# A change to a kernel

A Trainium2 kernel in raw Bass. Each change is traced through the code before it is run; then its result is given, and at the end why.

## The inputs

From the reference program:

~~~python
D_MODEL = 2048
BATCH = 1
SEQ = 512
DEPTH = 1
HEAD_DIM = 64
ATTN_GROUPS = ((128, 1), (512, 4), (2048, 16))
N_ATTN_GROUPS = len(ATTN_GROUPS)
ATTN_HEADS_PER_GROUP = 8
ATTN_HEADS = N_ATTN_GROUPS * ATTN_HEADS_PER_GROUP
ATTN_WIDTH = ATTN_HEADS * HEAD_DIM
ATTN_OUT_WIDTH = ATTN_HEADS_PER_GROUP * HEAD_DIM
ALIBI_MAX_BIAS = 8.0
RWKV_HEADS = 16
RWKV_WIDTH = RWKV_HEADS * HEAD_DIM
DECAY_LORA = 64
ICLR_LORA = 64
GATE_LORA = 160
N_DIRS = 2
N_BRANCHES = 2
RWKV_IN_WIDTH = 3 * RWKV_WIDTH + DECAY_LORA + ICLR_LORA + GATE_LORA
IN_WIDTH = 3 * ATTN_WIDTH + RWKV_IN_WIDTH + N_BRANCHES * D_MODEL
FFN_HIDDEN = -(-8 * D_MODEL // (3 * 256)) * 256
RMS_EPS = 1e-6
GN_EPS = 64e-5
L2_EPS = 1e-12
NEG_INF = -1e30
kernel_name = 'hybrid_dilated_attn_rwkv7_swiglu'
_drawn_inputs = setup_inputs
def setup_inputs(seed: int = 0) -> dict:
    key = jax.random.key(seed)
    ks = jax.random.split(key, 26)
    f32 = jnp.float32
    def nrm(k, shape, scale):
        return jax.random.normal(k, shape, f32) * scale
    L, C = DEPTH, RWKV_WIDTH
    ramp = jnp.linspace(-6.0, -1.0, C, dtype=f32)
    return {
        'x': nrm(ks[0], (BATCH, SEQ, D_MODEL), 1.0),
        'norm1_w': 1.0 + nrm(ks[1], (L, D_MODEL), 0.05),
        'w_in': nrm(ks[2], (L, D_MODEL, IN_WIDTH), D_MODEL ** -0.5),
        'b_gate': nrm(ks[3], (L, N_BRANCHES, D_MODEL), 0.1),
        'q_norm_w': 1.0 + nrm(ks[4], (L, HEAD_DIM), 0.05),
        'k_norm_w': 1.0 + nrm(ks[5], (L, HEAD_DIM), 0.05),
        'shift_mu_prev': jax.random.uniform(ks[6], (L, RWKV_IN_WIDTH), f32, 0.0, 0.5),
        'shift_mu_next': jax.random.uniform(ks[7], (L, RWKV_IN_WIDTH), f32, 0.0, 0.5),
        'decay_w0': ramp + nrm(ks[8], (L, N_DIRS, C), 0.1),
        'decay_w2': nrm(ks[9], (L, N_DIRS, DECAY_LORA, C), 0.5 * DECAY_LORA ** -0.5),
        'iclr_a0': nrm(ks[10], (L, N_DIRS, C), 0.1),
        'iclr_a2': nrm(ks[11], (L, N_DIRS, ICLR_LORA, C), 0.5 * ICLR_LORA ** -0.5),
        'gate_g2': nrm(ks[12], (L, GATE_LORA, C), GATE_LORA ** -0.5),
        'k_k': 0.85 + nrm(ks[13], (L, C), 0.05),
        'k_a': 1.0 + nrm(ks[14], (L, C), 0.05),
        'r_k': nrm(ks[15], (L, RWKV_HEADS, HEAD_DIM), 0.1),
        'ln_x_w': 1.0 + nrm(ks[16], (L, C), 0.05),
        'ln_x_b': nrm(ks[17], (L, C), 0.02),
        'w_branch_attn': nrm(ks[18], (L, ATTN_OUT_WIDTH, D_MODEL), ATTN_OUT_WIDTH ** -0.5),
        'w_branch_rwkv': nrm(ks[19], (L, C, D_MODEL), C ** -0.5),
        'w_out': nrm(ks[20], (L, D_MODEL, D_MODEL), D_MODEL ** -0.5),
        'norm2_w': 1.0 + nrm(ks[21], (L, D_MODEL), 0.05),
        'w_ffn_gate': nrm(ks[22], (L, D_MODEL, FFN_HIDDEN), D_MODEL ** -0.5),
        'w_ffn_up': nrm(ks[23], (L, D_MODEL, FFN_HIDDEN), D_MODEL ** -0.5),
        'w_ffn_down': nrm(ks[24], (L, FFN_HIDDEN, D_MODEL), FFN_HIDDEN ** -0.5),
    }
def setup_inputs(seed=0):
    import zlib
    import numpy as np
    out = dict(_drawn_inputs(seed))
    spreads = {}
    factors = {'b_gate': 4.112,
     'q_norm_w': 8.0,
     'k_norm_w': 8.0,
     'decay_w2': 4.689,
     'iclr_a0': 4.052,
     'k_k': 4.098,
     'k_a': 2.991,
     'ln_x_w': 3.573,
     'ln_x_b': 8.0}
    for name, (base, spread) in spreads.items():
        noise = np.random.default_rng([zlib.crc32(name.encode()), seed]).standard_normal(out[name].shape)
        drawn = base * np.exp(spread * noise) if base else spread * noise
        out[name] = __import__('jax').numpy.asarray(drawn.astype(out[name].dtype))
    for name, factor in factors.items():
        out[name] = (out[name] * factor).astype(out[name].dtype)
    return out
~~~

## The kernel

This version passes the check below. Parts that the changes do not touch are left out, as marked.

~~~python
from contextlib import ExitStack
import numpy as np
import concourse.bass as bass
from concourse import mybir
F32 = mybir.dt.float32
F32R = mybir.dt.float32r
ALU = mybir.AluOpType
ACT = mybir.ActivationFunctionType
AX = mybir.AxisListType
P = 128
SEQ, D_MODEL = 512, 2048
TT = SEQ // P
KD = D_MODEL // P
HEAD_DIM = 64
ATTN_GROUPS = ((128, 1), (512, 4), (2048, 16))
ATTN_HPG = 8
ATTN_HEADS = 24
ATTN_WIDTH = ATTN_HEADS * HEAD_DIM
RW = 1024
# ... lines 20 to 38 left out
CH = 64
NCH = SEQ // CH
NQ = 4
HALF = 32
PARAMS = {}
# ... lines 44 to 51 left out
N_PARAM_A = PARAMS["w0"][0]
# ... lines 53 to 56 left out
def two_faced(nc, ctx, name, shape):
    with nc.sbuf_tensor(name + "_rounded", shape, F32R) as rounded:
        pass
    return rounded, ctx.enter_context(nc.sbuf_tensor(name + "_plain", shape, F32))
# ... lines 61 to 79 left out
def load_slab(sp, g, n, parts):
    if n.c >= 2:
        sp.wait_ge(g.w_lo_ready, n.count(2))
    at = 0
# ... lines 84 to 98 left out
def products(pe, g, n, ks, bank, hi, lo, start=True, stop=True):
# ... lines 100 to 106 left out
def param(g, name, i=0, n=1):
    at = PARAMS[name][0] + i
    return g.params[:, at:at + n]
# ... lines 110 to 128 left out
def attention_consts(pool, g, consts):
    pool.memset(g.sel[:, :, :], 0.0).then_inc(consts, 1)
    pool.wait_ge(consts, 1)
    pool.affine_select(out=g.sel[:, :, :], in_=g.sel[:, :, :], compare_op=ALU.not_equal, fill=1.0, base=0,
                       pattern=[[-1, ATTN_HPG], [0, HEAD_DIM]], channel_multiplier=1).then_inc(consts, 1)
# ... lines 134 to 160 left out
NUNIT = 2 * 2 * NCH
AHEAD = 4
NSET = AHEAD + 1
# ... lines 164 to 170 left out
HS = SEQ // 2
PE_SLOT = (("x1", "u"), ("ab", "v"), ("lx", "u"), ("ak", "v"), ("x3", "u"), ("ta", "v"), ("tb", "v"), ("qg", "u"),
           ("tk", "v"), ("tv", "v"), ("yh", "u"), ("akv", "v"), ("ts", "u"))
GATE_SHARE = {"ab": 2, "ak": 2, "tb": 3, "tv": 2, "akv": 3, "ts": 4}
DVE_SLOT = (("ab", "v"), ("xadd", "u"), ("ak", "v"), ("decays", "w"), ("qg", "u"), ("operands", "w"), ("state", "u"))
ACT_SLOT = (("x1", "u"), ("wx", "u"), ("ta", "v"), ("tb", "v"), ("ux", "u"), ("tk", "v"), ("tv", "v"),
            ("exps", "w"), ("vbd", "w"), ("st", "u"), ("akv", "v"), ("y", "u"))
SLOTS = range(-AHEAD - 1, NUNIT)
def tiles_before(slot):
    first, last, total = AHEAD + 1, NUNIT - AHEAD, KD * NGATE
# ... lines 181 to 183 left out
    ends = 13 * AHEAD
# ... lines 185 to 202 left out
def bonus_in(slot):
    b, odd = divmod(slot + AHEAD - 1, 2)
    return b if not odd and 0 <= b < 2 * NPAIR else None
def unit_at(slot, which):
    return slot + {"u": 0, "v": AHEAD, "w": AHEAD + 1}[which]
def has_stage(name, n):
    if not 0 <= n < NUNIT:
# ... lines 210 to 220 left out
PE_AT, DVE_AT, ACT_AT = (slot_counts(s) for s in (PE_SLOT, DVE_SLOT, ACT_SLOT))
def phase_scan(nc, g, a, zt, yt, nb, yb):
    w_in = a["w_in"].rearrange("l (k p) n -> (l p) k n", p=P)
    with ExitStack() as ctx:
        sb = lambda n, s, d=F32: ctx.enter_context(nc.sbuf_tensor(n, s, d))
        sem = nc.alloc_semaphore
# ... lines 227 to 232 stand in the diff
        r_in, k_in, kk_in, sw_in, ic_in, v_in = (sb(n, [P, NQ, CH]) for n in ("r_in", "k_in", "kk_in", "sw_in", "ic_in", "v_in"))
        cum, ex, e_inv, b0 = (sb(n, [P, NQ, CH]) for n in ("cum", "ex", "e_inv", "b0"))
        e_in, e_ex = sw_in, ex
        a_bd, b_bd, k_bd, v_bd, ak_bd = (sb(n, [P, NQ, P]) for n in ("a_bd", "b_bd", "k_bd", "v_bd", "ak_bd"))
        n_sb = sb("n_sb", [P, NQ, CH])
        y_sb = sb("y_sb", [P, NQ, CH])
        x1, w_bd, u_bd, qg = (sb(n, [P, NQ, P]) for n in ("x1", "w_bd", "u_bd", "qg"))
        state = [sb(f"state{s}", [P, NQ, P]) for s in S2]
        xar = [sb(f"xar{i}", [P, NQ, 3 * CH]) for i in range(NSET)]
        rb, rk, v_t = ([sb(f"{n}{i}", [P, NQ, P]) for i in range(NSET)] for n in ("rb", "rk", "v_t"))
        low = [sb(f"low{s}", [P, NQ, P]) for s in S2]
        d_bd = [sb(f"d_bd{i}", [P, NQ, P]) for i in range(2)]
# ... lines 245 to 247 left out
        gate = [sb(f"gate{i}", [P, SEQ]) for i in range(2)]
        b_in, bonus = sb("b_in", [P, 5, HS]), sb("bonus", [P, HS])
        made, taken_dve, taken_act = sem("scan_made"), sem("scan_taken_dve"), sem("scan_taken_act")
        zeroed, prep_chain, prep_ready = sem("scan_zeroed"), sem("prep_chain"), sem("prep_ready")
        landed, n_stored, y_stored = sem("in_landed"), sem("n_stored"), sem("y_stored")
        n_landed = [sem(f"n_landed{i}") for i in range(2)]
        inverted, inv_chain = sem("inverted"), sem("inv_chain")
        inv_stored = [sem(f"inv_stored{i}") for i in range(2)]
        d_landed = [sem(f"d_landed{i}") for i in range(2)]
        w_landed = [sem(f"gate_w_landed{i}") for i in range(RING)]
        hi_ready, lo_ready, w_used, gate_taken = sem("gate_hi_ready"), sem("gate_lo_ready"), sem("gate_w_used"), sem("gate_taken")
        gate_stored = [sem(f"gate_stored{i}") for i in range(2)]
        b_landed, b_chain, b_summed, b_ready, b_stored = (sem(n) for n in ("b_landed", "b_chain", "b_summed", "b_ready", "b_stored"))
        N_ZERO = 5 + 2 + 2 + 2
        def place(n):
            it, s = divmod(n, 2)
            h, i = divmod(it, NCH)
            return s, h, (i * CH if s == 0 else SEQ - CH - i * CH)
# ... lines 266 to 269 left out
        def bonus_slot(b):
            return 2 * b - AHEAD + 1
# ... lines 272 to 282 left out
        with nc.Block() as block:
            @block.gpsimd
            def _(pool):
# ... lines 286 to 289 left out
                for it in range(NUNIT // 2):
# ... lines 291 to 296 left out
                    for j in range(HALF - 2, 0, -1):
# ... lines 298 to 303 left out
                        pool.tensor_tensor(m[:, 0:j, j + 1:HALF], m[:, 0:j, j + 1:HALF], st, ALU.add).then_inc(inv_chain, 1)
# ... lines 305 to 308 left out
            def _(sp):
                def load(n):
                    s, h, at = place(n)
                    rows = lambda base: zt[base + h * (NQ * P):base + (h + 1) * (NQ * P), at:at + CH].rearrange("(q p) c -> p q c", p=P)
                    for dst, base in ((sw_in, ROW_SW + s * RW), (kk_in, ROW_KK), (ic_in, ROW_IC + s * RW), (k_in, ROW_RKV + RW),
                                      (r_in, ROW_RKV), (v_in, ROW_RKV + 2 * RW)):
                        sp.dma_start(dst[:, :, :], rows(base)).then_inc(landed, 16)
# ... lines 316 to 321 left out
                def store_gate(c):
                    if c is not None:
                        row = ROW_MIX + (c + EARLY_GATES) * P
                        sp.wait_ge(gate_taken, c + 1)
                        sp.dma_start(zt[row:row + P, :], gate[c % 2][:, :]).then_inc(gate_stored[c % 2], 16)
# ... lines 327 to 329 left out
                for slot in SLOTS:
# ... lines 331 to 333 left out
                    if 0 <= v < NUNIT:
# ... lines 335 to 337 left out
                        if s == 1:
# ... lines 339 to 341 left out
                            for z in S2:
                                src = nb[it % 4, z].rearrange("q (e i) t -> (q e) i t", e=2)
                                for hb in range(2):
                                    at = 8 * (2 * hb + z)
                                    sp.dma_start(blocks[it % 2][at:at + 8, :, :],
                                                 src[:, hb * HALF:(hb + 1) * HALF, hb * HALF:(hb + 1) * HALF]).then_inc(n_landed[it % 2], 16)
                    b = bonus_in(slot - 1)
                    if b is not None:
                        sp.wait_ge(b_ready, b + 1)
                        sp.dma_start(bonus_rows(b, ROW_BONUS), bonus[:, :]).then_inc(b_stored, 16)
                    b = bonus_in(slot + 1)
                    if b is not None:
                        for i, row in enumerate((ROW_RKV, ROW_RKV + RW, ROW_RKV + 2 * RW, ROW_IC, ROW_IC + RW)):
                            sp.dma_start(b_in[:, i, :], bonus_rows(b, row)).then_inc(b_landed, 16)
                    store_gate(slab_done(slot - 1)[0])
                    if slot % 2 and 0 <= slot + 1 < NUNIT:
# ... lines 358 to 361 left out
                        for s in S2:
                            n = 2 * it + s
                            if n >= 2:
                                sp.wait_ge(made, PE_AT["x3", n - 2])
                            else:
                                sp.wait_ge(zeroed, N_ZERO)
                            for hb in range(2):
                                src = yb[it % 2, 8 * (2 * hb + s):8 * (2 * hb + s) + 8, :].rearrange("(q e) (i t) -> e i q t", e=2, t=HALF)
                                for e in range(2):
                                    at = CH * e + HALF * hb
                                    sp.dma_start(d_bd[s][at:at + HALF, :, at:at + HALF], src[e]).then_inc(d_landed[s], 16)
                            for e in range(2):
                                at = CH * e
                                sp.dma_start(low[s][at:at + HALF, :, at + HALF:at + CH],
                                             nb[it % 4, s, :, at:at + HALF, HALF:CH].rearrange("q i t -> i q t")).then_inc(d_landed[s], 16)
                    for h in next_halves(slot + 1)[1:]:
                        weights(h)
                    if 0 <= w < NUNIT - 1:
                        sp.wait_ge(taken_dve, DVE_AT["operands", w])
                        sp.wait_ge(taken_act, ACT_AT["vbd", w])
                        load(w + 1)
                    if 0 <= u < NUNIT:
                        s, h, at = place(u)
# ... lines 385 to 392 stand in the diff
            @block.scalar
            def _(act):
                def compact(dst, src, sem_taken):
                    act.copy(dst[0:CH, :, :], src[0:CH, :, 0:CH])
                    act.copy(dst[CH:P, :, :], src[CH:P, :, CH:P]).then_inc(sem_taken, 1)
                def spread(dst, src, sem_taken):
                    act.copy(dst[0:CH, :, 0:CH], src[0:CH, :, :])
                    act.copy(dst[CH:P, :, CH:P], src[CH:P, :, :]).then_inc(sem_taken, 1)
# ... lines 401 to 406 left out
                def take_gate(c):
# ... lines 408 to 410 left out
                    act.copy(gate[c % 2][:, :], gbank[c % 2][:, :]).then_inc(gate_taken, 1)
                act.wait_ge(zeroed, N_ZERO)
                for slot in SLOTS:
# ... lines 414 to 417 left out
                    for name, which in ACT_SLOT:
# ... lines 419 to 427 left out
                        if name == "x1":
                            act.wait_ge(made, PE_AT["x1", n])
                            act.copy(x1[:, :, :], bank[0][:, :, :]).then_inc(taken_act, 1)
                        elif name == "ta":
                            act.wait_ge(made, PE_AT["ta", n])
                            compact(xar[st][:, :, CH:P], bank[4], taken_act)
                        elif name == "tb":
                            act.wait_ge(made, PE_AT["tb", n])
                            compact(rb[st][:, :, CH:P], bank[5], taken_act)
                        elif name == "wx":
                            act.wait_ge(made, PE_AT["x3", n])
# ... lines 439 to 441 left out
                        elif name == "tk":
                            act.wait_ge(made, PE_AT["tk", n])
                            compact(rk[st][:, :, CH:P], bank[1], taken_act)
                        elif name == "tv":
                            act.wait_ge(made, PE_AT["tv", n])
# ... lines 447 to 453 left out
                        elif name == "vbd":
                            act.wait_ge(landed, 96 * (n + 1))
                            if n >= 1:
                                act.wait_ge(made, PE_AT["tv", n - 1])
# ... lines 458 to 461 left out
                        elif name == "akv":
                            act.wait_ge(made, PE_AT["akv", n])
                            compact(xar[st][:, :, 0:CH], bank[3], taken_act)
                        elif name == "y":
                            act.wait_ge(made, PE_AT["yh", n])
                            if n >= 1:
                                act.wait_ge(y_stored, 16 * n)
                            act.copy(ordered(y_sb, s), bank[0][:, :, 0:CH]).then_inc(taken_act, 1)
                        elif name == "st":
                            act.wait_ge(made, PE_AT["yh", n])
# ... lines 472 to 478 left out
            def _(dve):
# ... lines 480 to 490 left out
                def bonus_terms(b):
# ... lines 492 to 494 left out
                    dve.tensor_tensor(b_in[:, 3, :], b_in[:, 3, :], b_in[:, 4, :], ALU.add).then_inc(b_chain, 1)
                    dve.wait_ge(b_chain, 4 * b + 1)
                    dve.tensor_scalar(b_in[:, 3, :], b_in[:, 3, :], -2.0, par("k_a"), ALU.add, ALU.mult).then_inc(b_chain, 1)
                    dve.wait_ge(b_chain, 4 * b + 2)
                    dve.scalar_tensor_tensor(out=b_in[:, 3, :], in0=b_in[:, 3, :], scalar=2.0, in1=b_in[:, 1, :],
                                             op0=ALU.add, op1=ALU.mult).then_inc(b_chain, 1)
# ... lines 501 to 503 left out
                def bonus_out(b):
# ... lines 505 to 507 left out
                    dve.tensor_tensor(bonus[:, :], b_in[:, 2, :], bonus_bank(bonus_slot(b))[:, 0:HS], ALU.mult).then_inc(b_ready, 1)
                for slot in SLOTS:
# ... lines 510 to 513 left out
                    for name, which in DVE_SLOT:
# ... lines 515 to 527 left out
                        if name == "ab":
                            dve.wait_ge(made, PE_AT["ab", n])
# ... lines 530 to 533 left out
                        elif name == "xadd":
                            dve.wait_ge(made, PE_AT["lx", n])
                            dve.tensor_tensor(xar[st][:, :, 0:P], xar[st][:, :, 0:P], bank[2][:, :, :], ALU.add).then_inc(taken_dve, 1)
                        elif name == "ak":
                            dve.wait_ge(made, PE_AT["ak", n])
# ... lines 539 to 542 left out
                        elif name == "decays":
# ... lines 544 to 547 left out
                            dve.tensor_tensor_scan(flat(cum), g.seg[:, :], sw, 0.0, ALU.mult, ALU.add).then_inc(prep_chain, 1)
# ... lines 549 to 552 left out
                            dve.scalar_tensor_tensor(out=ic_in[:, :, :], in0=ic_in[:, :, :], scalar=-1.0, in1=ka,
                                                     op0=ALU.add, op1=ALU.mult).then_inc(prep_chain, 1)
                            dve.wait_ge(prep_chain, links + 3)
                            dve.scalar_tensor_tensor(out=k_in[:, :, :], in0=ic_in[:, :, :], scalar=1.0, in1=k_in[:, :, :],
                                                     op0=ALU.add, op1=ALU.mult).then_inc(prep_chain, 1)
                        elif name == "qg":
                            dve.wait_ge(made, PE_AT["qg", n])
                            dve.tensor_tensor(qg[:, :, 0:CH], xar[st][:, :, P:3 * CH], bank[2][:, :, 0:CH], ALU.add)
                            dve.tensor_tensor(qg[:, :, CH:P], eyes, bank[2][:, :, CH:P], ALU.add).then_inc(taken_dve, 1)
                        elif name == "operands":
                            dve.wait_ge(taken_act, ACT_AT["exps", n])
                            dve.wait_ge(prep_chain, 4 * n + 4)
                            if n >= 1:
                                dve.wait_ge(made, PE_AT["tv", n - 1])
# ... lines 567 to 581 left out
                        elif name == "state":
                            dve.wait_ge(made, PE_AT["ts", n])
# ... lines 584 to 592 left out
            def _(pe):
# ... lines 594 to 695 left out
                for slot in SLOTS:
                    at, b = tiles_before(slot), bonus_in(slot)
                    c, left = slab_end(slot)
                    for name, which in PE_SLOT:
# ... lines 700 to 705 left out
                        if name in GATE_SHARE:
                            for at in range(at, tiles_after(slot, name)):
                                gate_tile(at, bonuses)
                            at = tiles_after(slot, name)
# ... lines 710 to 723 left out
ATT_PER_PAIR = 6
# ... lines 725 to 731 left out
NLOUT = 4
# ... lines 733 to 832 left out
def phase_project(nc, g, a, xt, zt, oat):
    w_in = a["w_in"].rearrange("l (k p) n -> (l p) k n", p=P)
    NP = ATTN_HPG // 2
    H = ATTN_HPG
    NH = 2 * N_SLOT
    with ExitStack() as ctx:
        sb = lambda n, s, d=F32: ctx.enter_context(nc.sbuf_tensor(n, s, d))
        ps = lambda n, s: ctx.enter_context(nc.psum_tensor(n, s, F32))
        sem = nc.alloc_semaphore
# ... lines 842 to 866 left out
        bank = [ps(f"slab_ps{i}", [P, SEQ]) for i in range(2)]
# ... lines 868 to 884 left out
        made, taken_dve, taken_act, chain = sem("pro_made"), sem("pro_taken_dve"), sem("pro_taken_act"), sem("pro_chain")
# ... lines 886 to 893 left out
        def rows(name, src, n):
            at = PARAMS[name][0]
            t, at = (rows_a, at) if at < N_PARAM_A else (rows_b, at - N_PARAM_A)
# ... lines 897 to 900 left out
        for nm, key in (("mu_prev", "shift_mu_prev"), ("mu_next", "shift_mu_next")):
            rows(nm, a[key][:, 0:26 * P].rearrange("l (k p) -> (l k) p", p=P), 26)
            at = PARAMS[nm][0] + 26
            row_loads.append((rows_a[at:at + 1, 0:32], a[key][:, 26 * P:26 * P + 32]))
        for nm, key in (("qn", "q_norm_w"), ("kn", "k_norm_w")):
            at = PARAMS[nm][0]
# ... lines 907 to 926 left out
        with nc.Block() as block:
            @block.sync
            def _(sp):
# ... lines 930 to 955 left out
                for t in range(TT):
                    sp.dma_start(x_tok[:, t, :], a["x"][0, t * P:(t + 1) * P, :]).then_inc(x_landed[t], 16)
                    if t == 0:
                        sp.wait_ge(zeroed, 2)
                        dst, src = row_loads[0]
# ... lines 961 to 969 left out
                for s in range(N_SLOT + 2):
# ... lines 971 to 982 left out
                    j, at = divmod(s - A0, ATT_PER_PAIR)
# ... lines 984 to 1049 left out
            def _(act):
# ... lines 1051 to 1079 left out
                for s in range(N_SLOT):
                    for name, n in pro_act(s):
# ... lines 1082 to 1125 left out
                        elif name == "job":
                            kind, z, p = LORA_JOBS[n]
                            src, dst = two_banks(sc_ps)[n % 2], lout[:, n % NLOUT, :]
# ... lines 1129 to 1139 left out
            def _(dve):
# ... lines 1141 to 1202 left out
                for s in range(N_SLOT + 1):
                    for name, n in pro_dve(s):
                        if name in ("shift", "take"):
# ... lines 1206 to 1226 left out
                            dve.scalar_tensor_tensor(out=o[r, 0:SEQ - 1], in0=src[r, 1:SEQ], scalar=param(g, "mu_next", ti)[r, :],
                                                     in1=o[r, 0:SEQ - 1], op0=ALU.mult, op1=ALU.add).then_inc(taken_dve, 1)
                        elif name == "floor":
                            dve.wait_ge(made, PE_DONE["heads", n])
# ... lines 1231 to 1233 left out
                            if n < A0:
                                dve.tensor_scalar(floor[:, :], heads_ps[:, :], 1.0 / HEAD_DIM, RMS_EPS, ALU.mult, ALU.add).then_inc(taken_dve, 1)
# ... lines 1236 to 1252 left out
                        elif name == "soft":
                            j, gr, e = att_unit(n)
                            nk, h = 2 * P if gr == 0 else P, 2 * j + e
                            dve.wait_ge(made, PE_DONE["scores", n])
# ... lines 1257 to 1267 left out
                        elif name == "file":
                            j, gr, e = att_unit(n)
                            r = slice(64 * e, 64 * e + 64)
                            dve.wait_ge(made, PE_DONE["sum", n])
# ... lines 1272 to 1278 left out
                        elif name == "rows":
                            dve.wait_ge(made, PE_DONE["turn_rows", n])
# ... lines 1281 to 1301 left out
                        elif name == "weigh":
                            j, gr = divmod(n, 3)
                            u = [u_all[i][:, j, :] for i in range(3)]
                            dve.wait_ge(made, PE_DONE["spread", n])
# ... lines 1306 to 1313 left out
            def _(pe):
# ... lines 1315 to 1364 left out
                for s in range(1, N_SLOT):
                    k = 0
                    for name, n, tiles in pro_pe(s):
# ... lines 1368 to 1405 left out
                        elif name == "turn_v0":
# ... lines 1407 to 1409 left out
                            for b, st in enumerate(vstarts(0)):
# ... lines 1411 to 1447 left out
                        if ins is not None:
                            ins.then_inc(made, 1)
# ... lines 1450 to 1454 left out
def phase_output(nc, g, a, zt, yt, xt, oat, out):
# ... lines 1456 to 1461 left out
    KA, KB = ATTN_HPG * HEAD_DIM // P, RW // P
# ... lines 1463 to 1466 left out
    with ExitStack() as ctx:
        sem = nc.alloc_semaphore
        bank = [ctx.enter_context(nc.psum_tensor(f"f_bank{i}", [P, SEQ], F32)) for i in range(8)]
        hid, plain = two_faced(nc, ctx, "hid", [P, 2 * HB, SEQ])
        hid_hi, hid_lo = hid[:, 0:HB, :], hid[:, HB:2 * HB, :]
        part = plain[:, 0:KD, :]
# ... lines 1473 to 1479 stand in the diff
        to_heads = plain[:, KD + 4, 0:2 * NP * NP].rearrange("p (q h) -> p q h", h=2 * NP)
        from_heads = plain[0:2 * NP, KD + 2:KD + 4, :].rearrange("h a n -> h (a n)").rearrange("h (q c) -> h q c", c=P)
        sq_sum, small, gate_f, t_sb = (g.after_oa[:, i, :] for i in range(4))
        sq = [g.after_oa[:, 4 + i, :] for i in range(2)]
        diag = [g.after_oa[:, 6 + i, :] for i in range(2)]
# ... lines 1485 to 1490 left out
        (merged_ready, mhi_ready, mlo_ready, part_ready, gated, mix_used, x2_ready, sq_ready, sq_added, sq_summed, s_ready, root, chain,
         h2hi_ready, h2lo_ready, diag_ready, spread, scaled, upped, sig_ready, gs_ready, hid_ready, hhi_ready, hlo_ready, turned, staged) = (sem("f_" + n) for n in (
# ... lines 1493 to 1495 left out
        z_landed = [sem(f"f_z_landed{i}") for i in range(4)]
        zb_landed = [sem(f"f_zb_landed{i}") for i in range(NP)]
        dg_ready, lifted, bg_ready = sem("g_dg_ready"), sem("g_lifted"), sem("g_bg_ready")
        xin_landed = [sem(f"f_xin_landed{i}") for i in range(2)]
        out_stored = sem("f_out_stored")
        (w_ready, mean_made, d_ready, gsq_ready, var_made, gs_done, groot, gchain, gy_ready, bc_made, gn_chain, go_ready, ohi_ready,
         olo_ready, sel_ready, part_done) = (sem("g_" + n) for n in (
             "w_ready", "mean_made", "d_ready", "sq_ready", "var_made", "s_ready", "root", "chain", "y_ready", "bc_made", "gn_chain",
             "o_ready", "ohi_ready", "olo_ready", "sel_ready", "part_done"))
        y_landed = [sem(f"y_landed{i}") for i in range(4)]
        gate_landed, bonus_landed = sem("gate_landed"), sem("bonus_landed")
        oa_landed, oa_high, oa_ready, mix_ready = sem("oa_landed"), sem("oa_high"), sem("oa_ready"), sem("f_mix_ready")
# ... lines 1508 to 1527 left out
        with nc.Block() as block:
            @block.sync
            def _(sp):
                def branch_load(load):
                    m = next(x for x in range(2 * KD) if branch_place(x)[0] == load)
                    of, k = branch_place(m)[1], branch_place(m)[3]
                    w, n0 = (w_a, m * P) if m < SB else (w_b, (m - SB) * P)
                    if load >= 2:
                        sp.wait_ge(g.w_lo_ready, branch_used(m))
# ... lines 1537 to 1544 stand in the diff
                                 ).then_inc(z_landed[i], 16)
                def zb_load(p):
                    sp.wait_ge(go_ready, p + 1)
# ... lines 1548 to 1557 stand in the diff
                sp.dma_start(bonus, zt[ROW_BONUS:ROW_BONUS + RW, :].rearrange("(q p) n -> p q n", p=P)).then_inc(bonus_landed, 16)
                branch_load(1)
                for i in range(1, 4):
                    za_load(i)
                branch_load(2)
                branch_load(3)
                for p in range(NP):
# ... lines 1565 to 1577 left out
                with sp.Fori(0, NBLK) as b:
                    with sp.Fori(0, HB) as i:
                        for j, w in enumerate((w_g, w_u)):
# ... lines 1581 to 1584 left out
                for n in range(KD):
                    t, q = n % TT, n // TT
                    sp.wait_ge(staged, n + 1)
                    sp.dma_start(out[0, t * P:(t + 1) * P, q * SEQ:(q + 1) * SEQ], plain[:, n, :]).then_inc(out_stored, 16)
                sp.wait_ge(out_stored, 16 * KD)
            @block.tensor
            def _(pe):
                def branch_slab(m):
                    pe.wait_ge(g.w_lo_ready, m + 1)
                    if 4 <= m < SB + 4:
                        pe.wait_ge(part_done, m - 3)
                    elif m >= SB + 4:
                        pe.wait_ge(part_ready, m - SB - 3)
                    hi, lo = (g.oa_hi, g.oa_lo) if m < SB else (g.or_hi, g.or_lo)
                    wh, wl, n = branch_tiles(g.w_hi, m), branch_tiles(g.w_lo, m), branch_place(m)[3]
                    for k in range(n):
                        pe.matmul(bank[m % 4][:, :], wl[:, k, :], hi[:, k, :], start=k == 0, stop=False)
                        pe.matmul(bank[m % 4][:, :], wh[:, k, :], lo[:, k, :], start=False, stop=False)
                        ins = pe.matmul(bank[m % 4][:, :], wh[:, k, :], hi[:, k, :], start=False, stop=k == n - 1)
                    ins.then_inc(g.w_used, 1)
                def mean(p):
# ... lines 1606 to 1622 stand in the diff
                branch_slab(2)
                for p in range(4, NP):
                    variance(p)
                for m in range(3, 7):
                    branch_slab(m)
                pe.wait_ge(gy_ready, 1)
                for p in range(NP):
                    if p >= 2:
                        pe.wait_ge(gn_chain, p - 1)
                    pe.matmul(bank[4 + p % 2][:, :], from_heads[:, p, :], gy, start=True, stop=True).then_inc(bc_made, 1)
                    branch_slab(7 + p)
                branch_slab(15)
                pe.wait_ge(olo_ready, NP)
                for m in range(SB, SO):
                    branch_slab(m)
# ... lines 1638 to 1712 left out
            def _(act):
# ... lines 1714 to 1720 left out
                def gate_a(m):
                    act.wait_ge(z_landed[m // 4], 16)
                    act.activation(part[:, m, :], part[:, m, :], ACT.Sigmoid, bias=param(g, "b_gate", m)).then_inc(mix_ready, 1)
                def open_b(m):
                    act.wait_ge(zb_landed[m % NP], 32)
                    act.activation(gate_b[:, m, :], gate_b[:, m, :], ACT.Sigmoid, bias=param(g, "b_gate", KD + m)).then_inc(mix_ready, 1)
                def square(p):
# ... lines 1728 to 1734 stand in the diff
                    act.activation(bonus[:, p, :], bonus[:, p, :], ACT.Identity, bias=param(g, "lnb", p)).then_inc(lifted, 1)
# ... lines 1736 to 1744 stand in the diff
                    square(p)
                    high_branch(2 + p)
                gate_a(0)
                gate_a(1)
                for p in range(2, 6):
                    square(p)
                gate_a(2)
                for p in range(6, NP):
# ... lines 1753 to 1758 left out
                for p in range(NP):
# ... lines 1760 to 1763 left out
                for p in range(NP):
                    high_branch(9 + p)
                    act.wait_ge(go_ready, p + 1)
                    if p == 0:
                        act.wait_ge(oa_ready, KA)
                    act.copy(g.or_hi[:, p, :], go[p % 2]).then_inc(ohi_ready, 1)
# ... lines 1770 to 1780 left out
                with act.Fori(0, KD // 2 - 1) as i:
                    for j in range(2):
# ... lines 1783 to 1785 left out
                        act.activation(sq[j], one(x2[:, bass.ds(i * 2 + j, 1), :]), ACT.Square).then_inc(sq_ready, 1)
                split_hi(act, g, gate_up(0, 0, 0), KD)
                act.wait_ge(g.w_used, outp(0, KD - 1).count())
                for k in range(KD):
                    act.wait_ge(x2_ready, k + 1)
                    act.activation(act_hi[:, k, :], x2[:, k, :], ACT.Copy, scale=param(g, "norm2", k)).then_inc(h2hi_ready, 1)
                    if k == 3:
                        split_hi(act, g, gate_up(0, 0, 1), KD)
                for j in range(2):
                    act.wait_ge(sq_added, KD - 2)
                    act.activation(sq[j], x2[:, KD - 2 + j, :], ACT.Square).then_inc(sq_ready, 1)
# ... lines 1797 to 1822 left out
            def _(pool):
# ... lines 1824 to 1826 left out
                views = ((to_heads, [[2 * HEAD_DIM, NP], [-HEAD_DIM, 2 * NP]], 1),
                         (from_heads, [[2 * HEAD_DIM, NP], [1, P]], -HEAD_DIM))
# ... lines 1829 to 1832 left out
                for v, pat, chan in views:
                    pool.affine_select(out=v, in_=v, compare_op=ALU.is_ge, fill=0.0, base=HEAD_DIM - 1,
# ... lines 1835 to 1841 left out
                def gated_bonus(p):
# ... lines 1843 to 1845 left out
                    pool.tensor_tensor(bonus[:, p, :], bonus[:, p, :], gate[:, p, :], ALU.mult).then_inc(bg_ready, 1)
# ... lines 1847 to 1851 left out
                for p in range(NP):
# ... lines 1853 to 1855 left out
                for p in range(NP):
                    low_branch(9 + p)
                    pool.wait_ge(ohi_ready, p + 1)
                    pool.tensor_tensor(g.or_lo[:, p, :], go[p % 2], g.or_hi[:, p, :].bitcast(F32), ALU.subtract).then_inc(olo_ready, 1)
# ... lines 1860 to 1889 left out
                        for j in range(2):
                            split_lo(pool, g, down(b, i, j), HB)
            @block.vector
            def _(dve):
                def gate_attn(m):
                    dve.wait_ge(g.w_used, m + 1)
# ... lines 1896 to 1913 stand in the diff
                    ins.then_inc(gchain, 1)
                    glinks[0] += 1
                    dve.wait_ge(gchain, glinks[0])
                for p in (0, 1, 2, 3):
                    add(p)
                    if p % 2:
# ... lines 1920 to 1924 left out
                for p in (4, 5, 6, 7):
                    add(p)
# ... lines 1927 to 1936 left out
                dve.wait_ge(var_made, NP)
                dve.tensor_scalar(gs, bank[6][0:2 * NP, :], 1.0 / HEAD_DIM, GN_EPS, ALU.mult, ALU.add).then_inc(gs_done, 1)
# ... lines 1939 to 1943 left out
                glink(dve.tensor_tensor(gt, gy, gy, ALU.mult))
                glink(dve.tensor_tensor(gt, gt, gs, ALU.mult))
                glink(dve.tensor_scalar(gt, gt, -0.5, 1.5, ALU.mult, ALU.add))
                dve.tensor_tensor(gy, gy, gt, ALU.mult).then_inc(gy_ready, 1)
                for m in range(4, 7):
                    gate_attn(m)
# ... lines 1950 to 1961 stand in the diff
                    dve.wait_ge(g.w_used, SB + m + 1)
                    dve.wait_ge(mix_ready, KD + m + 1)
                    if m >= 4:
                        dve.wait_ge(mlo_ready, m - 3)
                    dve.tensor_tensor(merged[m % 4], gate_b[:, m, :], bank[m % 4][:, :], ALU.mult).then_inc(part_ready, 1)
                    dve.wait_ge(part_ready, m + 1)
                    dve.tensor_tensor(merged[m % 4], part[:, m, :], merged[m % 4], ALU.add).then_inc(merged_ready, 1)
                dve.memset(sq_sum, 0.0).then_inc(chain, 1)
                dve.wait_ge(chain, 1)
                with dve.Fori(0, KD // 2 - 1) as i:
                    for j in range(2):
                        dve.wait_ge(g.w_used, outp(i, j).count())
                        dve.wait_ge(xin_landed[j], i * 16 + 16)
                        dve.tensor_tensor(one(x2[:, bass.ds(i * 2 + j, 1), :]), bank[4 + j][:, :], xin[j], ALU.add).then_inc(x2_ready, 1)
                        dve.wait_ge(sq_ready, i * 2 + (j + 1))
                        dve.wait_ge(sq_added, i * 2 + j)
                        dve.tensor_tensor(sq_sum, sq_sum, sq[j], ALU.add).then_inc(sq_added, 1)
                for j in range(2):
                    dve.wait_ge(g.w_used, outp(0, KD - 2 + j).count())
                    dve.wait_ge(xin_landed[j], 16 * (KD // 2))
                    dve.tensor_tensor(x2[:, KD - 2 + j, :], bank[4 + j][:, :], xin[j], ALU.add).then_inc(x2_ready, 1)
                def low(k):
                    dve.wait_ge(h2hi_ready, k + 1)
                    dve.scalar_tensor_tensor(out=act_lo[:, k, :], in0=x2[:, k, :], scalar=param(g, "norm2", k),
# ... lines 1986 to 1988 left out
                for j in range(2):
                    dve.wait_ge(sq_ready, KD - 1 + j)
                    dve.wait_ge(sq_added, KD - 2 + j)
                    dve.tensor_tensor(sq_sum, sq_sum, sq[j], ALU.add).then_inc(sq_added, 1)
                dve.wait_ge(sq_summed, 1)
                dve.tensor_scalar(ms2, bank[4][:, 0:TT], 1.0 / D_MODEL, RMS_EPS, ALU.mult, ALU.add).then_inc(s_ready, 1)
# ... lines 1995 to 2006 left out
                with dve.Fori(0, NBLK) as b:
# ... lines 2008 to 2022 left out
                    with dve.Fori(0, KD // 2) as i:
                        for j in range(2):
                            dve.wait_ge(g.w_used, down(b, i, j).count())
                            x = one(x2[:, bass.ds(i * 2 + j, 1), :])
                            dve.tensor_tensor(x, x, bank[j][:, :], ALU.add).then_inc(x2_ready, 1)
# ... lines 2028 to 2030 left out
def build(nc, a, out):
    g = Shared()
    with ExitStack() as ctx:
        zt = nc.dram_tensor("zt", [ROW_END, SEQ], F32, kind="Internal").ap()
        yt = nc.dram_tensor("yt", [2, RW, SEQ], F32, kind="Internal").ap()
# ... lines 2036 to 2038 left out
        sb = lambda n, s, d=F32: ctx.enter_context(nc.sbuf_tensor(n, s, d))
        g.ident = sb("ident", [P, P])
        g.head_ones = sb("head_ones", [P, P])
# ... lines 2042 to 2067 left out
        act, g.act_plain = two_faced(nc, ctx, "act", [P, 2 * KD, SEQ])
# ... lines 2069 to 2088 left out
~~~

## The check

Each version is built for the chip and then run in the instruction-level simulator with its race detector on. The run must end, and the outputs must be finite and agree with the reference within bounds. A version can fail by a data race, a semaphore race, a deadlock, NaN or inf, wrong values, a read of memory that it has not written, or a refusal by the build. The simulator fills memory that was never written with NaN and refuses most reads of bytes that still belong to an earlier tile.

## Change 1, to the kernel above

~~~diff
--- before.py
+++ after.py
@@ -227,6 +227,10 @@
         S2 = range(2)
         bank = [ctx.enter_context(nc.psum_tensor(f"sbank{b}", [P, NQ, P], F32)) for b in range(6)]
         gbank = [ctx.enter_context(nc.psum_tensor(f"gbank{b}", [P, SEQ], F32)) for b in range(2)]
+        with ExitStack() as early:
+            early.enter_context(nc.sbuf_tensor("before_y", [P, 9 * CH], F32))
+            y_early = early.enter_context(nc.sbuf_tensor("y_early", [P, 2 * NQ, SEQ], F32))
+        y_loaded = sem("y_loaded")
         ends = sb("g_ends", [P, ROW_BYTES // 2 // (4 * NQ), NQ])
         g_end = [ends[:, i, :] for i in range(NSET + 1)]
         w_lo, w_raw, w_hi = g.ring_lo, g.ring_raw, g.ring_hi
@@ -385,8 +389,15 @@
                         sp.wait_ge(taken_act, ACT_AT["y", u])
                         sp.dma_start(yt[s, h * NQ * P:(h + 1) * NQ * P, at:at + CH].rearrange("(q p) c -> p q c", p=P),
                                      y_sb[:, :, :]).then_inc(y_stored, 16)
+                    if u == NUNIT - AHEAD:
+                        sp.wait_ge(made, PE_AT["tv", NUNIT - 1])
+                        sp.wait_ge(y_stored, 16 * (u + 1))
+                        for z in S2:
+                            sp.dma_start(y_early[:, z * NQ:(z + 1) * NQ, :], yt[z, 0:NQ * P, :].rearrange("(q p) n -> p q n", p=P)
+                                         ).then_inc(y_loaded, 16)
                 store_gate(slab_done(NUNIT - 1)[0])
                 sp.wait_ge(y_stored, 16 * NUNIT)
+                sp.wait_ge(y_loaded, 32)
                 sp.wait_ge(b_stored, 16 * 2 * NPAIR)
                 for i in range(2):
                     sp.wait_ge(gate_stored[i], 16 * ((NGATE - i + 1) // 2))
@@ -1473,7 +1484,10 @@
         merged = [plain[:, KD + i, :] for i in range(4)]
         xin = [plain[:, KD + 4 + i, :] for i in range(2)]
         NP = NPAIR
-        wkv, y_back, bonus, gate = (g.act_plain[:, k * NP:(k + 1) * NP, :] for k in range(4))
+        sums, y_back, bonus, gate = (g.act_plain[:, k * NP:(k + 1) * NP, :] for k in range(4))
+        def wkv(p, n=1):
+            at = (p + NQ) % NP
+            return sums[:, at:at + n, :] if n > 1 else sums[:, at, :]
         gate_b = g.act_plain[:, KD:2 * KD, :]
         gsq, go = ([y_back[:, k + i, :] for i in range(2)] for k in (0, 2))
         gs, gy, gt = (y_back[0:2 * NP, k, :] for k in (4, 5, 6))
@@ -1537,8 +1551,8 @@
                     sp.dma_start(g.w_raw[load % 2][:, :, :].rearrange("p (k j) n -> p k (j n)", j=of), w[:, :, n0:n0 + of * P]
                                  ).then_inc(g.w_landed[load % 2], 16)
                 def y_load(q):
-                    for z, dst in enumerate((wkv, y_back)):
-                        sp.dma_start(dst[:, 2 * q:2 * q + 2, :], yt[z, 2 * q * P:(2 * q + 2) * P, :].rearrange("(q p) n -> p q n", p=P)
+                    for z, dst in enumerate((wkv(2 * q, 2), y_back[:, 2 * q:2 * q + 2, :])):
+                        sp.dma_start(dst, yt[z, 2 * q * P:(2 * q + 2) * P, :].rearrange("(q p) n -> p q n", p=P)
                                      ).then_inc(y_landed[q], 16)
                 def za_load(i):
                     sp.dma_start(part[:, 4 * i:4 * i + 4, :], zt[ROW_MIX + 4 * i * P:ROW_MIX + 4 * (i + 1) * P, :].rearrange("(q p) n -> p q n", p=P)
@@ -1548,10 +1562,9 @@
                     for m in (p, NP + p):
                         row = ROW_MIX + D_MODEL + m * P
                         sp.dma_start(gate_b[:, m, :], zt[row:row + P, :]).then_inc(zb_landed[p], 16)
-                y_load(0)
                 branch_load(0)
                 sp.dma_start(oa_f, oat.rearrange("k p n -> p k n")).then_inc(oa_landed, 16)
-                for q in range(1, 4):
+                for q in range(2, 4):
                     y_load(q)
                 za_load(0)
                 sp.dma_start(gate, zt[ROW_GATE:ROW_GATE + RW, :].rearrange("(q p) n -> p q n", p=P)).then_inc(gate_landed, 16)
@@ -1606,17 +1619,19 @@
                     pe.wait_ge(w_ready, p + 1)
                     if p >= 2:
                         pe.wait_ge(d_ready, p - 1)
-                    pe.matmul(bank[4 + p % 2][:, :], g.head_ones[:, :], wkv[:, p, :], start=True, stop=True).then_inc(mean_made, 1)
+                    pe.matmul(bank[4 + p % 2][:, :], g.head_ones[:, :], wkv(p), start=True, stop=True).then_inc(mean_made, 1)
                 def variance(p):
                     pe.wait_ge(gsq_ready, p + 1)
                     pe.matmul(bank[6][0:2 * NP, :], to_heads[:, p, :], gsq[p % 2], start=p == 0, stop=p == NP - 1).then_inc(var_made, 1)
-                for p in range(6):
+                for p in range(4):
                     mean(p)
                 pe.wait_ge(oa_ready, KA)
                 branch_slab(0)
+                mean(4)
+                mean(5)
+                branch_slab(1)
                 mean(6)
                 mean(7)
-                branch_slab(1)
                 pe.wait_ge(sel_ready, 6)
                 for p in range(4):
                     variance(p)
@@ -1728,7 +1743,7 @@
                     act.wait_ge(d_ready, p + 1)
                     if p >= 2:
                         act.wait_ge(var_made, p - 1)
-                    act.activation(gsq[p % 2], wkv[:, p, :], ACT.Square).then_inc(gsq_ready, 1)
+                    act.activation(gsq[p % 2], wkv(p), ACT.Square).then_inc(gsq_ready, 1)
                 def lift(p):
                     if p == 0:
                         act.wait_ge(bonus_landed, 16)
@@ -1736,9 +1751,9 @@
                 def high_merged(m):
                     act.wait_ge(merged_ready, m + 1)
                     act.copy(act_hi[:, m, :], merged[m % 4]).then_inc(mhi_ready, 1)
-                act.wait_ge(oa_landed, 16)
                 for m in range(2):
                     high_branch(m)
+                act.wait_ge(oa_landed, 16)
                 for k in range(KA):
                     act.copy(g.oa_hi[:, k, :], oa_f[:, k, :]).then_inc(oa_high, 1)
                 for p in range(2):
@@ -1896,18 +1911,18 @@
                     dve.wait_ge(mix_ready, m + 1)
                     dve.tensor_tensor(part[:, m, :], part[:, m, :], bank[m % 4][:, :], ALU.mult).then_inc(part_done, 1)
                 def add(p):
-                    if p % 2 == 0:
+                    if p >= NQ and p % 2 == 0:
                         dve.wait_ge(y_landed[p // 2], 32)
-                    dve.tensor_tensor(wkv[:, p, :], wkv[:, p, :], y_back[:, p, :], ALU.add).then_inc(w_ready, 1)
+                    dve.tensor_tensor(wkv(p), wkv(p), y_back[:, p, :], ALU.add).then_inc(w_ready, 1)
                 def centre(p):
                     dve.wait_ge(mean_made, p + 1)
-                    dve.scalar_tensor_tensor(out=wkv[:, p, :], in0=bank[4 + p % 2][:, :], scalar=-1.0 / HEAD_DIM, in1=wkv[:, p, :],
+                    dve.scalar_tensor_tensor(out=wkv(p), in0=bank[4 + p % 2][:, :], scalar=-1.0 / HEAD_DIM, in1=wkv(p),
                                              op0=ALU.mult, op1=ALU.add).then_inc(d_ready, 1)
                 def weigh(p):
                     dve.wait_ge(gsq_ready, p + 1)
                     if p == 0:
                         dve.wait_ge(gate_landed, 16)
-                    dve.scalar_tensor_tensor(out=wkv[:, p, :], in0=wkv[:, p, :], scalar=param(g, "lnw", p), in1=gate[:, p, :],
+                    dve.scalar_tensor_tensor(out=wkv(p), in0=wkv(p), scalar=param(g, "lnw", p), in1=gate[:, p, :],
                                              op0=ALU.mult, op1=ALU.mult).then_inc(dg_ready, 1)
                 glinks = [0]
                 def glink(ins):
@@ -1950,12 +1965,12 @@
                 dve.wait_ge(dg_ready, NP)
                 for p in range(NP):
                     dve.wait_ge(bc_made, p + 1)
-                    dve.tensor_tensor(wkv[:, p, :], wkv[:, p, :], bank[4 + p % 2][:, :], ALU.mult).then_inc(gn_chain, 1)
+                    dve.tensor_tensor(wkv(p), wkv(p), bank[4 + p % 2][:, :], ALU.mult).then_inc(gn_chain, 1)
                     dve.wait_ge(gn_chain, p + 1)
                     dve.wait_ge(bg_ready, p + 1)
                     if p >= 2:
                         dve.wait_ge(olo_ready, p - 1)
-                    dve.tensor_tensor(go[p % 2], wkv[:, p, :], bonus[:, p, :], ALU.add).then_inc(go_ready, 1)
+                    dve.tensor_tensor(go[p % 2], wkv(p), bonus[:, p, :], ALU.add).then_inc(go_ready, 1)
                     gate_attn(7 + p)
                 gate_attn(15)
                 for m in range(KD):
~~~

### Trace

1. The diff, hunk by hunk.
- Hunk 1: allocates `before_y` [P, 576] and `y_early` [P, 8, 512], frees both at once, adds the semaphore `y_loaded`.
- Hunk 2: at `u == NUNIT - AHEAD` the sync queue waits on `made` and `y_stored`, then loads `yt[z, 0:512, :]` into `y_early`. It waits for `y_loaded` 32 at the end.
- Hunk 3: `wkv` becomes `sums`; `wkv(p, n)` rotates the row by `NQ`.
- Hunks 4, 5: `y_load` uses the rotation; `y_load(0)` and `y_load(1)` are dropped.
- Hunk 6: `mean` reads `wkv(p)`; means 4 to 7 and slabs 0, 1 are reordered.
- Hunks 7, 8: `square` reads `wkv(p)`; the `oa_landed` wait moves below `high_branch(0..1)`.
- Hunks 9, 10: `add` waits on `y_landed` only for p ≥ 4; the rest is renaming.

2. Constants. NCH = 8, NUNIT = 32, AHEAD = 4, NQ = 4, SLOTS runs from -5 to 31. The vector loops cover p = 0..7, so NP = 8. `y_early` takes 8·512·4 = 16384 bytes per partition and `before_y` takes 2304. Both are freed before `ends`, so the standing total does not grow.

3. Are the source rows of `yt` complete? `place(n)` gives `it = n // 2`, `h = it // 8`. Units 0..15 have h = 0 and write rows 0:512, both directions, all eight chunks. The new load runs at u = 28. Stores 0..28 have been issued by then, 29 in all, and the wait is `y_stored` ≥ 16·29 = 464, the full count. Later stores have h = 1 and write rows 512:1024, which are disjoint. The source is ordered.

4. Can the new `y_stored` wait be met by different increments? Stores 29 to 31 are issued by the same queue after this wait, so only stores 0..28 can reach 464. `y_loaded` receives two DMAs, and the single wait is for 32, the full sum. No semaphore race arises here.

5. Deadlock? `PE_AT["tv", 31]` belongs to the "v" stage, unit slot + 4, so slot 27. The sync queue is at slot 28 and has already issued every `load`, the last at w = 30, slot 25. Up to `tv` 31 the PE needs nothing issued later than this wait. `y_stored` 464 follows from `taken_act` for y 28, waited just above. Both waits can be met.

6. Which scan tiles does `y_early` overlie? `two_faced` shows that a freed tensor's address goes to the next allocation. So `before_y` starts where `ends` starts and `y_early` starts 2304 bytes later. The size of `ends` depends on `ROW_BYTES`, which is left out, and so is whether the ring tiles sit here. If `ends` fills those 2304 bytes, the 16 KiB cover `r_in` to `v_in` (6 KiB), `cum` to `b0` (4 KiB), and `a_bd`, `b_bd`, `k_bd` (2 KiB each). The sum is exactly 16 KiB, and it ends before `v_bd`. The printed lines do not prove this layout.

7. Are those tiles finished at the load? The last "w" stages (decays, exps, operands, vbd) for unit 31 run in slot 26. In `PE_SLOT` the stages ab, ak, ta, tb, tk of unit 31 come before `tv`, and the Trainium skill, TensorE: Matmul & The Clock Gate, states that matmuls complete in program order. The existing line `dve.wait_ge(made, PE_AT["tv", n - 1])` in "operands" uses the same `tv` count before the block-diagonal operands are rewritten. So `tv` 31 covers the PE readers, and through them the vector and scalar producers. `akv` comes after `tv`; under the layout of step 6 `ak_bd` lies outside the range. No race shows, though the PE bodies are left out.

8. The rotation by hand. `wkv(p)` is `act_plain` row (p + 4) % 8.
- p = 0..3 map to rows 4..7; `y_back[:, 0:4]` is rows 8..11. These are eight contiguous rows of 2 KiB, the shape of `y_early`, with z = 0 first and z = 1 second.
- `y_load(2)`: `wkv(4, 2)` is rows 0:2, `y_back[:, 4:6]` is rows 12:14.
- `y_load(3)`: `wkv(6, 2)` is rows 2:4, `y_back[:, 6:8]` is rows 14:16.
`add(4)` waits `y_landed[2]` 32 and `add(6)` waits `y_landed[3]` 32. Both counts match. No slice wraps past row 8.

9. Who writes `act_plain` rows 4..11 before the first read? `add(0)` now has no wait and executes `dve.tensor_tensor(wkv(p), wkv(p), y_back[:, p, :], ALU.add)`, reading rows 4 and 8 of `g.act_plain`. Before the change `y_load(0)` and `y_load(1)` wrote these heads under that name. Both loads are gone. In the output phase no printed line writes rows 4..11 before `add(0)`: the remaining loads hit rows 0..3, 12..15, `bonus` (16..23) and `gate` (24..31). The only new writer is the DMA into `y_early`, a separate tensor named "y_early".

10. Can `y_early` and `act_plain` be the same bytes? `act_plain` comes from `two_faced(nc, ctx, "act", ...)` in `build`. The design needs rows 4..11 to coincide with `y_early`, so the allocation must be made after the scan tiles are freed, with row 4 landing on the start of `y_early`. The lines that fix the order and the offset are left out. Both cases can be followed.
- The addresses coincide. The bytes were last written as `y_early`, a tile allocated and freed earlier. `add(0)` reads them as `act_plain`, which has not written them. The check refuses most reads of bytes that still belong to an earlier tile.
- The addresses differ. Rows 4..11 then hold what another user left. That is another tile's data, refused in the same way.

11. Does `two_faced` weaken step 10? `g.or_hi[:, p, :].bitcast(F32)` is read under the name that wrote it. The printed uses of `plain` and `act_plain` each write through the plain view before reading it, as the DMAs into `part`, `bonus` and `gate` do. No printed line hands data from a freed tensor to a later one, so nothing printed exempts this read.

12. The PE reorder. `mean(4)` still waits `w_ready` 5 and `d_ready` 3, and `mean(7)` waits `d_ready` 6. Slabs 0 and 1 use banks 0 and 1; the means use banks 4 and 5. `branch_slab(0)` needs `w_lo_ready` 1 and `oa_ready`, which come from the pool and vector engines. The scalar engine does its part for them before `square(0)`; on the vector engine the waits on means 0 to 3 stand in front of `oa_ready`, and the PE issues those means before it waits for `oa_ready`. The vector order between the `centre` calls is partly left out; the PE order only places slab 0 earlier, which adds no cycle.

13. The scalar reorder. The copies from `oa_f` still follow `act.wait_ge(oa_landed, 16)`. By its name and its pairing with `low_branch`, `high_branch` handles branch weights; its body is left out. `branch_load(0)` and `branch_load(1)` are issued by the sync queue without a wait, since only `load >= 2` waits. This step closes on the kept wait.

14. Weighing. The scan-phase waits close in steps 3 to 5. A race on the overlaid scan tiles is possible only if the layout differs from step 6. The read in `add(0)` of `act_plain` rows 4 and 8, with no writer under that name, occurs on every schedule. The forecast is that the simulator refuses that read as bytes still owned by the earlier tile. A pass would need the ownership check to accept the handover between names.

Verdict before the run: it reads memory that it has not written, or goes out of bounds (chance of passing: 27 in 100).

### Result

The version read memory that it had not written, or went out of bounds.

~~~text
RuntimeError: Attempt to read data for sbuf tensor act_plain (id: 141) accessed memory that's potentially conflicting with
  - y_early (line 232, 
~~~

## Why change 1 failed

Another version passed the same check. Against the failing version:

~~~diff
--- before.py
+++ after.py
@@ -229,7 +229,7 @@
         gbank = [ctx.enter_context(nc.psum_tensor(f"gbank{b}", [P, SEQ], F32)) for b in range(2)]
         with ExitStack() as early:
             early.enter_context(nc.sbuf_tensor("before_y", [P, 9 * CH], F32))
-            y_early = early.enter_context(nc.sbuf_tensor("y_early", [P, 2 * NQ, SEQ], F32))
+            y_early = g.y_early = early.enter_context(nc.sbuf_tensor("y_early", [P, 2 * NQ, SEQ], F32))
         y_loaded = sem("y_loaded")
         ends = sb("g_ends", [P, ROW_BYTES // 2 // (4 * NQ), NQ])
         g_end = [ends[:, i, :] for i in range(NSET + 1)]
@@ -1486,8 +1486,10 @@
         NP = NPAIR
         sums, y_back, bonus, gate = (g.act_plain[:, k * NP:(k + 1) * NP, :] for k in range(4))
         def wkv(p, n=1):
-            at = (p + NQ) % NP
-            return sums[:, at:at + n, :] if n > 1 else sums[:, at, :]
+            t, at = (g.y_early, p) if p < NQ else (sums, p - NQ)
+            return t[:, at:at + n, :] if n > 1 else t[:, at, :]
+        def backward(p):
+            return g.y_early[:, NQ + p, :] if p < NQ else y_back[:, p, :]
         gate_b = g.act_plain[:, KD:2 * KD, :]
         gsq, go = ([y_back[:, k + i, :] for i in range(2)] for k in (0, 2))
         gs, gy, gt = (y_back[0:2 * NP, k, :] for k in (4, 5, 6))
@@ -1913,7 +1915,7 @@
                 def add(p):
                     if p >= NQ and p % 2 == 0:
                         dve.wait_ge(y_landed[p // 2], 32)
-                    dve.tensor_tensor(wkv(p), wkv(p), y_back[:, p, :], ALU.add).then_inc(w_ready, 1)
+                    dve.tensor_tensor(wkv(p), wkv(p), backward(p), ALU.add).then_inc(w_ready, 1)
                 def centre(p):
                     dve.wait_ge(mean_made, p + 1)
                     dve.scalar_tensor_tensor(out=wkv(p), in0=bank[4 + p % 2][:, :], scalar=-1.0 / HEAD_DIM, in1=wkv(p),
~~~

The change drops `y_load(0)` and `y_load(1)` and lets a scan-phase DMA fill `y_early`. It then reads those heads through `g.act_plain`: `wkv(p)` is row (p + 4) % 8, so rows 4..7, and `y_back[:, p, :]` is rows 8..11. `add(0)` has no wait and is likely the refused read, rows 4 and 8; the message names the two tensors but no instruction. The deciding rule is the checker's, stated with the check and shown in the message: a read under `act_plain` of bytes last written as `y_early` is refused. The message also confirms that the two tensors overlap.

The passing version keeps the handle as `g.y_early`. For p < NQ, `wkv(p)` and `backward(p)` go through it, so writer and reader share one name. For p ≥ NQ the rows stay 0..3 and 12..15. This is more than silencing, since the address that is read no longer depends on where `act_plain` lands.

On a chip the failing read would be correct if `y_early` starts exactly at row 4 and `sp.wait_ge(y_loaded, 32)` precedes the output phase. The 2304-byte `before_y` pad is likely there for that alignment, but the offsets are not printed, so the code does not settle it; not run. `two_faced` also overlays two names, yet the printed readers of `act_plain` in the earlier kernel followed DMAs under that name.

The trace in hindsight. Steps 9 and 10 decided it: rows 4..11 of `act_plain` had no writer under that name, and the only new writer was `y_early`. One clause of step 12 is false: the PE order does not place only slab 0 earlier, since `branch_slab(1)` also moves ahead of `mean(6)` and `mean(7)`; the scalar engine's part of both slabs' inputs comes before `square(0)`, and the PE still issues `mean(0)` to `mean(3)` before it waits for `oa_ready`, so its conclusion stands. The message settles the fork of step 10 as far as overlap goes: the conflicting tile is `y_early`; the exact offset stays open. The passing version keeps the scan-phase load and both reorders, so the doubts of steps 6, 7, 12 and 13 raised no report in the simulator. Step 6 guessed the size of `ends`, and steps 7, 10, 12 and 13 rested on left-out lines.

To carry over. When a load moves to an earlier phase and lands in a tensor that is allocated and freed there, check that every later reader uses that tensor's handle. Most reads through another tensor over the same bytes are refused until that tensor has written them itself.
